# A change to a kernel

A Trainium2 kernel in raw Bass. Each change is traced through the code before it is run; then its result is given, and at the end why.

## The inputs

From the reference program:

~~~python
D_MODEL = 1024
BATCH = 1
SEQ = 256
DEPTH = 1
GRID_W = 64
CTX_LEN = 256
D_MIX = D_MODEL
CONV_CH = D_MIX // 2
CONV_WIDTH = 31
N_HEADS = 8
HEAD_DIM = (D_MIX - CONV_CH) // N_HEADS
ATTN_W = N_HEADS * HEAD_DIM
NA_ROWS = 8
NA_COLS = 16
QB_W = 16
KB_W = 32
N_EXPERTS = 16
D_EXPERT = 2048
EC_FACTOR = 2
N_MOD = 6
EPS = 1e-6
NEG_INF = -1e30
W_IN_COLS = 2 * CONV_CH + 3 * ATTN_W
DEPTH_2 = 2
CHUNK = 64
Q_BLOCK = 128
N_A_LAYERS = DEPTH_2 // 2
N_B_LAYERS = DEPTH_2 - N_A_LAYERS
NEG = -1e30
A_HEADS = 16
A_HEAD_DIM = D_MODEL // A_HEADS
IDX_HEADS = 8
IDX_DIM = 64
TOPK_MAX = 256
A_IN_COLS = A_HEADS * A_HEAD_DIM + 2 * A_HEAD_DIM + IDX_HEADS * IDX_DIM + IDX_DIM + IDX_HEADS
N_BUCKETS = 32
MAX_DISTANCE = 128
B_HEADS = 16
QK_NOPE = 64
QK_ROPE = 32
QK_DIM = QK_NOPE + QK_ROPE
V_DIM = 64
KV_LORA = 256
Q_LORA = 384
ROPE_THETA = 10000.0
D_FF = 4 * D_MODEL
_drawn_inputs = setup_inputs
def setup_inputs(seed=0):
    out = dict(first_inputs(seed))
    for name, value in second_inputs(seed + 1).items():
        if name != "x":
            out[name + "_2"] = value
    return out
def setup_inputs(seed=0):
    import zlib
    import numpy as np
    out = dict(_drawn_inputs(seed))
    spreads = {}
    factors = {'norm_mix_g': 3.491,
     'conv_b': 2.843,
     'conv_ln_g': 3.9,
     'conv_ln_b': 3.824,
     'rpb': 5.154,
     'norm_ffn_g': 2.805,
     'a_q_norm_2': 8.0,
     'a_k_norm_2': 8.0,
     'kv_norm_2': 8.0,
     'kv_lora_norm_2': 8.0,
     'k_norm_2': 8.0,
     'b_attn_norm_2': 8.0,
     'b_q_lora_norm_2': 8.0,
     'b_q_norm_2': 8.0}
    for name, (base, spread) in spreads.items():
        noise = np.random.default_rng([zlib.crc32(name.encode()), seed]).standard_normal(out[name].shape)
        drawn = base * np.exp(spread * noise) if base else spread * noise
        out[name] = jnp.asarray(drawn.astype(out[name].dtype))
    for name, factor in factors.items():
        out[name] = (out[name] * factor).astype(out[name].dtype)
    return out
~~~

## The kernel

This version passes the check below. Parts that the changes do not touch are left out, as marked.

~~~python
from contextlib import ExitStack
import numpy as np
import concourse.bass as bass
from concourse import mybir
F32 = mybir.dt.float32
F32R = mybir.dt.float32r
ALU = mybir.AluOpType
ACT = mybir.ActivationFunctionType
AX = mybir.AxisListType.X
P = 128
T = 256
NT = T // P
D = 1024
KD = D // P
# ... lines 15 to 17 left out
GRID_W = 64
# ... lines 19 to 22 left out
NA_ROWS, NA_COLS = 8, 16
HD = 64
RPB_R, RPB_C = 2 * NA_ROWS - 1, 2 * NA_COLS - 1
# ... lines 26 to 30 left out
HEADS = 16
IDX_HEADS = 8
N_TOP = T // 4
A_COLS = 1736
A_K, A_V, A_QI, A_KI, A_WI = 1024, 1088, 1152, 1664, 1728
N_BUCKETS = 32
REL = 2 * T - 1
QK_NOPE, QK_ROPE, QK_DIM = 64, 32, 96
# ... lines 39 to 46 left out
C_ID, C_TRI, C_ONE, C_IOTA, C_COL, C_CHK, C_COS, C_SIN, C_REV, C_CHR, C_END = (
    0, 128, 256, 384, 416, 480, 608, 672, 736, 864, 992)
V_C, V_CC, V_MIX, V_FFN, V_A, V_KV, V_B, V_MLP = 0, 8, 16, 24, 32, 40, 48, 56
V_CB, V_LG, V_LB, V_KVL, V_QL, V_AQ, V_AK, V_KN, V_QN, V_END = 72, 76, 80, 84, 86, 89, 90, 91, 92, 93
def constants():
# ... lines 52 to 59 left out
    first = np.clip(qc - NA_COLS // 2, 0, GRID_W - NA_COLS)
# ... lines 61 to 73 left out
    half, exact = N_BUCKETS // 2, N_BUCKETS // 4
# ... lines 75 to 83 left out
        self.fills, self.signals, self.at, self.last, self.marks = [0] * 8, [0] * 8, {}, 7, {}
    def add(self, name, chunk=None, among=range(8)):
# ... lines 86 to 88 left out
        self.last = b
# ... lines 90 to 96 left out
    def filled(self, name):
        b, _, n, chunk = self.at[name]
        return (self.full[b], n) if chunk is None else (self.chunk_used, chunk + 1)
    def fill_sem(self, name):
        return self.full[self.at[name][0]]
    def drain_sem(self, name):
        return self.free[self.at[name][0]]
    def wait_free(self, eng, name):
        b, n, _, _ = self.at[name]
        if n:
            eng.wait_ge(self.free[b], n)
# ... lines 108 to 113 left out
        self.eng, self.sem, self.n, self.turn = eng, sem, 0, 0
# ... lines 115 to 122 left out
def two_blocks(nc, I, out, rel_scratch):
    ctx = ExitStack()
    with ctx:
        def sb(name, shape, dtype=F32, scope=ctx):
            return scope.enter_context(nc.sbuf_tensor(name, shape, dtype))
        sems = {}
        def sem(name):
            if name not in sems:
                sems[name] = ctx.enter_context(nc.semaphore(name))
            return sems[name]
        REGIONS = {"ring": [SLOTS, SLOT], "xn": [NT, D], "feat": [4096], "big": [6144], "mid": [4096], "low": [4096],
                   "prob": [2048]}
        with ExitStack() as overlay:
            ring, xn, feat, big, mid, low, prob = (sb(n, [P] + w, scope=overlay) for n, w in REGIONS.items())
# ... lines 137 to 140 left out
        vT = sb("vT", [P, V_END])
        modT = sb("modT", [P, 3, 4, 4, 2])
        cw = sb("cw", [P, 4, TAPS])
        sc = sb("sc", [P, KD, 32])
        A1 = sb("A1", [P, 2, KD])
        A2 = sb("A2", [P, KD])
        B2 = sb("B2", [P, KD])
        AB2 = sb("AB2", [P, 2, KD])
        wr = sb("wr", [P, KD, N_EXP])
# ... lines 150 to 152 left out
        bank = [ctx.enter_context(nc.psum_tensor(f"bank{b}", [P, 512], F32)) for b in range(8)]
        def cut(region, at, *shape):
            n = int(np.prod(shape))
            v = region[:, at:at + n]
            if len(shape) == 2:
                v = v.rearrange("p (a b) -> p a b", a=shape[0])
            if len(shape) == 3:
                v = v.rearrange("p (a b c) -> p a b c", a=shape[0], b=shape[1])
            return v
# ... lines 162 to 165 left out
        ident, tri, ones, reverse, chkmask_r = (con[:, c:c + P] for c in (C_ID, C_TRI, C_ONE, C_REV, C_CHR))
        iota, colmask, chkmask = con[:, C_IOTA:C_IOTA + CAP], con[:, C_COL:C_COL + GRID_W], con[:, C_CHK:C_CHK + P]
        eps, warm = stat(1), stat(1)
        ctxt = cut(low, 0, NT, D)
        sg = cut(low, 2048, 4, T)
        acc = cut(low, 3072, 4, T)
        ytm = cut(low, 2048, NT, CONV_CH)
        g1bc, g2y = cut(low, 0, D), low[:, 1024:1536]
        mixT = cut(feat, 0, KD, T)
        bias = cut(big, 0, NT, NA_HEADS, T)
        vpad = cut(big, 4096, 4, T + 2 * PAD)
# ... lines 177 to 181 left out
        xnf = xn[:, :, :].rearrange("p t d -> p (t d)")
        qT1 = cut(xnf, 0, 4, T)
        kT1 = cut(mid, 0, 4, 512)
        v1 = cut(mid, 2048, 4, 512)
        browf = brow[:, :, :].rearrange("p a b -> p (a b)")
        pexp = [browf[:, 512 * i:512 * i + 512] for i in range(3)]
        pT = [cut(prob, 512 * i, 4, P) for i in range(4)]
        tmp = low[:, 1536:2048]
        G, Gw, gfin = cut(big, 4096, NT, 512), cut(big, 5120, NT, 512), cut(prob, 0, D)
        sgx, xsT, hid, hidT = low[:, 1536:2048], cut(low, 2048, KD, CAP), low[:, 2304:2816], cut(low, 2816, 4, P)
        S4, gst, ysb = low[:, 3328:3584], cut(low, 3584, NT, 4, CAP), prob[:, 1024:1536]
        affT, work16 = low[0:N_EXP, 3840:4096], prob[0:N_EXP, 1536:1792]
        hA = cut(prob, 0, KD, T)
        def parts(region, at, *shape):
            n = int(np.prod(shape))
            return tuple(cut(region, at + i * n, *shape) for i in range(2))
        hA2 = parts(feat_r, 0, KD, T)
        hx = [parts(feat_r, 0, KD, T), (cut(low_r, 0, KD, T), cut(mid_r, 2048, KD, T))]
        strips = cut(big, 0, HEADS, 384)
# ... lines 201 to 208 stand in the diff
        ckr, dq = cut(xnf, 0, NT, KV_LORA + QK_ROPE), cut(xnf, 576, NT, Q_LORA)
        ckvT, dqT = parts(low_r, 0, 2, T), parts(low_r, 1024, 3, T)
        kv = cut(mid, 0, NT, HEADS, 2 * HD)
        K3, Q3 = cut(big, 0, NT, HEADS, QK_DIM), cut(big, 3072, NT, HEADS, QK_DIM)
        q_squares, k_squares = cut(browf, 0, NT, HEADS // 2, QK_DIM), cut(prob, 0, NT * HEADS, QK_NOPE)
        kT3, qT3 = cut(low, 0, HEADS, T), cut(feat, 0, HEADS, T)
        boT = parts(big_r, 0, KD, T)
        bo = cut(xnf, 0, NT, D)
# ... lines 217 to 222 left out
        def chunk(src):
            chunks.append(src)
# ... lines 225 to 229 left out
        for i, name in enumerate("agqkv"):
# ... lines 231 to 246 left out
        ukv_c = chunk(cols(I["w_ukv_2"], 0, HEADS * 2 * HD))
# ... lines 248 to 299 left out
        banks = Banks([sem(f"bank_full{b}") for b in range(8)], [sem(f"bank_free{b}") for b in range(8)], chunk_used)
        def group(*names, chunk=None, among=range(8)):
            for i, name in enumerate(names):
                banks.add(name, chunk if i == len(names) - 1 else None, among)
        group("cvec", "vT")
# ... lines 305 to 319 left out
        def attention_groups(pre, n, among=range(8), beside={}):
            group(f"{pre}S0", f"{pre}S1", among=among)
            for i in range(n + 1):
# ... lines 323 to 326 left out
                if i:
                    group(f"{pre}O{i - 1}", among=among)
# ... lines 329 to 345 left out
        group(*(f"hT{i}" for i in range(4)), among=range(6))
        for i in range(2):
            group(f"pa{i}0", f"pa{i}1", chunk=pa_c[i])
        banks.mark("score")
        SCORE = bank[7]
# ... lines 351 to 357 stand in the diff
        group("q2T0", "q2T1", among=unscored)
        def pair_groups(pre, beside={}):
            group(f"{pre}S0", f"{pre}S1")
            for i in range(N_AT + 2):
                if i + 2 < N_AT:
# ... lines 363 to 365 left out
                if 0 < i <= N_AT:
                    group(f"{pre}O{i - 1}")
# ... lines 368 to 382 left out
            group(*(f"uq{t}{2 * n + m}" for t in range(NT) for m in range(2)), chunk=uq_c[n])
        group(*(f"k3T{i}" for i in range(8)), *(f"q3T{i}" for i in range(8)))
        pair_groups("la")
        out_groups("bo", wo3)
        group(*(f"m1T{i}" for i in range(4)))
# ... lines 388 to 401 stand in the diff
        in_parts += ["ckvT", "dqT0", "dqT1"] + [f"m1T{i}" for i in range(4)]
        pool_split = [pa_c[3]] + wo2 + first_mlp[0:1] + wo3 + first_mlp[1:2]
        def hi_out(name):
            return sem("hi_out"), in_parts.index(name) + 1
        def local_step(i):
# ... lines 407 to 409 left out
        def na_out(i):
            t, h = i // 8, i % 8
            p0 = HD * (h % 2)
            return (mixT[p0:p0 + HD, 4 + h // 2, t * P:(t + 1) * P][:, ::-1], bk(f"naO{i}")[p0:p0 + HD, 0:P])
        def drained(name):
            b, n, _, _ = banks.at[name]
            return banks.free[b], n + 1
        def bk(name):
            return bank[banks.bank(name)]
# ... lines 419 to 429 left out
        hs = [stat(NT * HEADS) for _ in range(3)]
        wis = stat(NT * IDX_HEADS).rearrange("p (t h) -> p t h", t=NT)
# ... lines 432 to 435 left out
        def _(sp):
            def stream(n, src, reuse=0, turn=0):
                if last_user(n, slot(n)):
                    sp.wait_ge(chunk_used, last_user(n, slot(n)) + turn)
                sp.dma_start(held_as(n, src), src).then_inc(slot_full[slot(n)], 16)
# ... lines 441 to 483 left out
        def _(pool):
# ... lines 485 to 495 left out
            def bias_rows(qr):
                for h in range(NA_HEADS):
                    p0 = GRID_W * (1 - qr % 2)
                    src = bass.AP(rpb.tensor, (h * RPB_R + NA_ROWS - 1 - qr) * RPB_C + NA_COLS - GRID_W,
                                  [[1, GRID_W], [RPB_C, T // GRID_W], [1, GRID_W]])
                    dst = bias[p0:p0 + GRID_W, qr // 2, h, :].rearrange("p (r c) -> p r c", c=GRID_W)
                    pool.dma_start(dst, src).then_inc(sem("ld_bias"), 16)
            for half in range(2):
                cs = slice(SLOT // 2 * half, SLOT // 2 * (half + 1))
# ... lines 505 to 511 left out
            for qr in range(4):
                bias_rows(qr)
            pool.wait_ge(*banks.filled("lg"))
            gf = I["norm_final_g"].rearrange("(a d) -> a d", a=1)
            pool.dma_start(gfin, gf.to_broadcast([P, D])).then_inc(sem("ld_gfin"), 16)
            pool.wait_ge(sem("xf"), NT)
# ... lines 518 to 523 stand in the diff
                for part in range(8):
                    cs = slice(width * part, width * (part + 1))
                    last = pool.tensor_tensor(low_part(n, 8 * width)[:, cs], loaded(n, 8 * width)[:, cs],
                                              high(n, 8 * width)[:, cs].bitcast(F32), ALU.subtract)
                last.then_inc(sem("w_low_pool"), 1)
            def heads_scaled(i):
                at, n = A_CUTS[i][0], NT * HEADS // 2
                pool.wait_ge(sem("q_scale"), i - 1)
                for t in range(NT):
                    h3 = pa[:, t, at:at + 512].rearrange("p (h d) -> p h d", d=HD)
                    r = hs[2][:, n * (i - 2) + t * 8:n * (i - 2) + (t + 1) * 8]
                    last = pool.tensor_tensor(h3, h3, r.unsqueeze(2).to_broadcast([P, 8, HD]), ALU.mult)
                last.then_inc(sem("q_normed"), 1)
            pool.wait_ge(sem("dup"), 1)
# ... lines 538 to 549 left out
        def _(act):
            link = Link(act, sem("act_order"))
            def rows(v, src, r):
                act.dma_start(v_rows[v:v + r, :], src.rearrange("(r c) -> r c", c=P)).then_inc(sem("ld_rows"), 16)
# ... lines 554 to 566 left out
            for v, name in ((V_AQ, "a_q_norm_2"), (V_AK, "a_k_norm_2")):
                for half in range(2):
                    act.dma_start(v_rows[v:v + 1, HD * half:HD * (half + 1)], I[name]).then_inc(sem("ld_rows"), 16)
# ... lines 570 to 579 left out
            def rms(name, src, junk, width, ready=None):
# ... lines 581 to 591 left out
            act.activation(sc[:, :, 0:2].rearrange("p k w -> p w k"),
                           vT[:, 0:2 * KD].rearrange("p (w k) -> p w k", w=2), ACT.Silu).then_inc(sem("silu_c"), 1)
# ... lines 594 to 630 left out
            for dst, src in ((kn_bc, I["k_norm_2"].rearrange("(a d) -> a d", a=1)), (qn_bc, I["b_q_norm_2"])):
                act.dma_start(dst[:, :], src[:, QK_NOPE:].to_broadcast([P, QK_ROPE])).then_inc(sem("ld_kn"), 16)
# ... lines 633 to 639 left out
            for i in range(2):
                act.wait_ge(*banks.filled(f"q{i}"))
                act.activation(qT1[:, 2 * i:2 * i + 2, :].rearrange("p a (t b) -> p (a t) b", t=NT)[:, :, ::-1],
                               bk(f"q{i}")[:, :].rearrange("p (a b) -> p a b", a=4), ACT.Copy, scale=HD ** -0.5).then_inc(banks.drain_sem(f"q{i}"), 1)
# ... lines 644 to 652 left out
            def attend(pre, step, out, signal, last_exp=None):
                def exp(i):
                    _, n, heads = step(i)
# ... lines 656 to 660 left out
                def output(i):
                    dst, src = out(i)
                    act.wait_ge(*banks.filled(f"{pre}O{i}"))
                    act.activation(dst, src, ACT.Copy).then_inc(signal(i), 1)
                exp(0)
                for i in range(N_AT):
# ... lines 667 to 670 left out
                    _, n, heads = step(i)
                    n = heads * n // P
                    act.wait_ge(*banks.filled(f"{pre}T{i}"))
                    act.activation(pT[i % 4][:, 0:n, :], bk(f"{pre}T{i}")[:, 0:n * P].rearrange("p (a b) -> p a b", a=n),
                                   ACT.Copy).then_inc(banks.drain_sem(f"{pre}T{i}"), 1)
# ... lines 676 to 678 left out
            def attend_pairs(pre, parts_out, between=None):
                def exp(i):
                    _, n, heads = tile_step(i)
# ... lines 682 to 686 left out
                def high_out(j):
                    rows, tokens = pair_rows(j)
                    act.wait_ge(*banks.filled(f"{pre}X{j}"))
                    act.activation(parts_out[0][:, rows, tokens],
                                   bk(f"{pre}X{j}")[:, 0:T].rearrange("p (a b) -> p a b", a=2), ACT.Copy).then_inc(sem(pre + "_hi"), 1)
                exp(0)
                for i in range(N_AT):
# ... lines 694 to 697 left out
                    act.activation(pT[i % 4][:, 0:n, :], bk(f"{pre}T{i}")[:, 0:n * P].rearrange("p (a b) -> p a b", a=n),
                                   ACT.Copy).then_inc(banks.drain_sem(f"{pre}T{i}"), 1)
# ... lines 700 to 774 left out
            def project_out(i):
                a, b = A_CUTS[i]
                act.wait_ge(*banks.filled(f"pa{i}1"))
                act.activation(pa[:, 1, a:b], bk(f"pa{i}1")[:, 0:b - a], ACT.Copy).then_inc(banks.drain_sem(f"pa{i}1"), 1)
            def head_rms(name, n, scale, count):
                act.wait_ge(sem(name + "_ss"), count)
                act.activation(hs[1][:, 0:n], hs[0][:, 0:n], ACT.Sqrt, bias=eps, scale=scale)\
                    .then_inc(sem(name + "_root"), 1)
            def query_squares(i, tiles=range(NT)):
                at = A_CUTS[i][0]
                for t in tiles:
                    act.wait_ge(*banks.filled(f"pa{i}{t}"))
                    act.activation(pa[:, t, at:at + 512], bk(f"pa{i}{t}")[:, :], ACT.Copy)
                    act.activation(squares[:, i - 2, t, :], bk(f"pa{i}{t}")[:, :], ACT.Square)\
                        .then_inc(banks.drain_sem(f"pa{i}{t}"), 1)
            def query_root(i):
                act.wait_ge(sem("q_ss"), i - 1)
                n = NT * HEADS // 2
                cs = slice(n * (i - 2), n * (i - 1))
                act.activation(hs[1][:, cs], hs[0][:, cs], ACT.Sqrt, bias=eps, scale=1.0 / HD).then_inc(sem("q_root"), 1)
            project_out(0)
            project_out(1)
# ... lines 797 to 802 stand in the diff
                    weights_high(wo2[0])
                    query_squares(2, [1])
                    query_root(2)
                act.wait_ge(*banks.filled(f"ix{g}"))
                if g >= 2:
                    act.wait_ge(sem("ix_used"), g - 1)
                act.activation(rel2[g % 2], bk(f"ix{g}")[:, :], ACT.Relu, scale=HD ** -0.5)\
                    .then_inc(banks.drain_sem(f"ix{g}"), 1)
            query_squares(3)
            def queries_out(pair):
                for i in pair:
                    act.wait_ge(*banks.filled(f"q2T{i}"))
                    act.activation(qT2[:, 2 * i:2 * i + 2, :], bk(f"q2T{i}")[:, :].rearrange("p (a b) -> p a b", a=2), ACT.Copy,
                                   scale=vT[:, V_AQ:V_AQ + 1]).then_inc(banks.drain_sem(f"q2T{i}"), 1)
# ... lines 817 to 833 left out
            for name, dst, v in (("bT", hkv, V_KV), ("bTq", hb, V_B)):
                for i in range(4):
# ... lines 836 to 838 left out
                    for k in (2 * i, 2 * i + 1):
                        last = act.activation(dst[0][:, k, :], bk(f"bT{i}")[:, (k % 2) * T:(k % 2 + 1) * T], ACT.Copy,
                                              scale=vT[:, v + k:v + k + 1])
                    last.then_inc(sem("hi_out"), 1)
            weights_high(ukv_c)
            def latents_high(name, dst, v, k0, nk):
                act.wait_ge(*banks.filled(name))
                for k in range(nk):
                    last = act.activation(dst[0][:, k0 + k, :], bk(name)[:, k * T:(k + 1) * T], ACT.Copy,
                                          scale=vT[:, v + k0 + k:v + k0 + k + 1])
                last.then_inc(sem("hi_out"), 1)
            rms("rkv", ckr, cut(prob, 0, NT, KV_LORA), KV_LORA, lambda t: [drained(f"ckr{t}")])
            ss_kr = norms["rkr"][0]
            for t in range(NT):
                last = act.activation(cut(prob, 1300, NT, QK_ROPE)[:, t, :], ckr[:, t, KV_LORA:], ACT.Square,
# ... lines 854 to 857 left out
            rms("rq", dq, cut(prob, 512, NT, Q_LORA), Q_LORA, lambda t: [drained(f"dq{t}")])
            weights_high(uq_c[1])
            for n in range(4):
                act.wait_ge(*banks.filled(f"ukv1{n}"))
                act.activation(kv[:, 1, 4 * n:4 * n + 4, :], bk(f"ukv1{n}")[:, :].rearrange("p (a b) -> p a b", a=4),
                               ACT.Copy).then_inc(banks.drain_sem(f"ukv1{n}"), 1)
# ... lines 864 to 866 left out
            for half in range(2):
                if half:
                    act.wait_ge(sem("q3_ss"), half)
                for t in range(NT):
                    for m in range(2):
                        g, h = f"uq{t}{2 * half + m}", 8 * half + 4 * m
                        src = bk(g)[:, 0:4 * QK_DIM].rearrange("p (a b) -> p a b", a=4)
                        act.wait_ge(*banks.filled(g))
                        act.activation(Q3[:, t, h:h + 4, :], src, ACT.Copy)
                        act.activation(q_squares[:, t, 4 * m:4 * m + 4, :], src, ACT.Square).then_inc(banks.drain_sem(g), 1)
# ... lines 877 to 879 left out
            def heads_out(name, dst, v, pairs):
                for i in pairs:
                    act.wait_ge(*banks.filled(f"{name}{i}"))
                    act.activation(dst[0:QK_DIM, 2 * i:2 * i + 2, :],
                                   bk(f"{name}{i}")[0:QK_DIM, :].rearrange("p (a b) -> p a b", a=2), ACT.Copy,
                                   scale=vT[0:QK_DIM, v:v + 1]).then_inc(banks.drain_sem(f"{name}{i}"), 1)
# ... lines 886 to 894 left out
        def _(pe):
# ... lines 896 to 900 left out
            def end(ins, name):
                ins.then_inc(chunk_used if banks.at[name][3] is not None else banks.fill_sem(name), 1)
# ... lines 903 to 1016 left out
            def attend(pre, step, scores, outputs, between=None):
                def score_group(i):
                    banks.wait_free(pe, f"{pre}S{i}")
                    _, n, heads = step(i)
# ... lines 1021 to 1026 left out
                for i in range(N_AT + 1):
                    if i + 2 < N_AT:
                        score_group(i + 2)
                    if i < N_AT:
                        _, n, heads = step(i)
# ... lines 1032 to 1036 left out
                    if i:
                        pe.wait_ge(*drained(f"{pre}T{i - 1}"))
                        banks.wait_free(pe, f"{pre}O{i - 1}")
# ... lines 1040 to 1042 left out
            def attend_pairs(pre, scores, outputs, token_out, order, between=None):
# ... lines 1044 to 1046 left out
                def turn_out(j):
                    rows, tokens = pair_rows(j)
                    t = j // 4
                    pe.wait_ge(*drained(f"{pre}O{8 * t + rows.stop - 1}"))
# ... lines 1051 to 1057 left out
                for i in range(N_AT + 2):
# ... lines 1059 to 1067 left out
                    if 0 < i <= N_AT:
                        pe.wait_ge(*drained(f"{pre}T{i - 1}"))
                        banks.wait_free(pe, f"{pre}O{i - 1}")
# ... lines 1071 to 1080 left out
            def na_scores(i, _):
                h, p0 = i % 8, HD * (i % 2)
# ... lines 1083 to 1129 left out
            for t in range(NT):
                for d in range(2):
                    pe.matmul(SUM[2 * t + d][:, :], ident, x[:, t, 512 * d:512 * d + 512], start=True, stop=False,
                              skip_group_check=True)
# ... lines 1134 to 1166 left out
            def expert(e, first, turn):
                for k in range(KD):
                    for t in range(NT):
                        last = pe.matmul(MISC[:, k * CAP:(k + 1) * CAP],
                                         xn[:, t, 2 * P * (k // 2) + k % 2:2 * P * (k // 2 + 1):2],
                                         G[:, t, bass.ds(e * CAP, CAP)], start=(t == 0), stop=(t == NT - 1),
                                         skip_group_check=True)
                last.then_inc(sem("ex_gather"), 1)
                pe.wait_ge(sem("ex_stage"), e + 1)
                for t in range(NT):
                    last = pe.transpose(TURN[:, t * P:(t + 1) * P],
                                        gst[:, t, :, :].rearrange("p a b -> p (a b)"), ident)
                last.then_inc(sem("ex_turn_s"), 1)
                pe.wait_ge(sem("ex_tokens"), e + 1)
                for i in range(8):
                    n = first + i
                    need(n, turn)
                    for kk in range(2):
                        k = 2 * (i % 4) + kk
                        for j in range(4):
                            last = pe.matmul((GATE if i < 4 else UP)[32 * j:32 * j + 32, :], xsT[:, k, :],
                                             held(n, 2)[:, kk, 512 * j:512 * j + 512], start=(k == 0), stop=(k == KD - 1))
# ... lines 1189 to 1191 left out
                for c in range(4):
                    last = pe.transpose(TURN[:, c * P:(c + 1) * P], hid[:, c::4], ident)
                last.then_inc(sem("ex_turn_h"), 1)
                pe.wait_ge(sem("ex_hidT"), e + 1)
                for j in range(4):
                    n = first + 8 + j
# ... lines 1198 to 1206 left out
                for t in range(NT):
                    for d in range(2):
                        last = pe.matmul(SUM[2 * t + d][:, :], S4[64 * d:64 * d + 64, t * P:(t + 1) * P],
                                         ysb[64 * d:64 * d + 64, :], start=False, stop=False, skip_group_check=True)
# ... lines 1211 to 1216 left out
            def project(i, tiles=range(NT)):
                a, b = A_CUTS[i]
                need_split(pa_c[i])
                for t in tiles:
                    token_major_split(f"pa{i}{t}", hA2, split_as(pa_c[i], KD, b - a), t * P, b - a)
# ... lines 1222 to 1224 left out
            for i in range(2):
                for t in range(NT):
                    pe.wait_ge(*drained(f"pa{i}{t}"))
            turn_tokens(pa[:, :, A_QI:A_KI], "qiT", 2, reverse)
            banks.wait_free(pe, "wi")
            for t in range(NT):
                last = pe.matmul(bk("wi")[:, t * IDX_HEADS:(t + 1) * IDX_HEADS], reverse, pa[:, t, A_WI:A_WI + IDX_HEADS],
# ... lines 1232 to 1262 stand in the diff
                              selm_r[:, t, 0:n].unsqueeze(1).to_broadcast([P, 2, n]),
                              start=False, stop=True, skip_group_check=True), f"saS{i}")
            project(2, [1])
            project(3)
            def turn_queries(half):
                pe.wait_ge(sem("q_normed"), half + 1)
                for i in (2 * half, 2 * half + 1):
                    banks.wait_free(pe, f"q2T{i}")
                    for k in (2 * i, 2 * i + 1):
                        for t in range(NT):
                            c = (k % 2) * T + t * P
                            last = pe.transpose(bk(f"q2T{i}")[:, c:c + P], pa[:, t, k * P:(k + 1) * P], reverse)
# ... lines 1275 to 1280 stand in the diff
                if i == LATE_QUERIES:
                    turn_queries(1)
            attend_pairs("sa", sa_scores, sa_values, pa, reverse, sa_between)
            def out_product(names, cs, hT, pre):
                for t in range(NT):
                    for j in range(4 * t, 4 * t + 4):
                        pe.wait_ge(*drained(f"{pre}X{j}"))
                    for n, c in enumerate(cs):
                        need_split(c)
                        token_major_split(f"{names}{t}{n}", hT, split_as(c, KD, 512), t * P, 512)
            out_product("ao", wo2, hA2, "sa")
            def mlp(layer):
                n0 = 2 * N_FC * layer
                def up(c, turn=0, turn_n=0):
                    n = mlp_chunk(layer, c, False)
                    need_split(n, turn_n)
                    for m in range(4):
                        if m % 2 == 0 and n0 + 2 * c + m // 2 > 1:
                            pe.wait_ge(sem("ml_relu"), n0 + 2 * c + m // 2 - 1 + turn)
                        for k in range(KD):
                            last = split_product(bank[m // 2][:, (m % 2) * T:(m % 2 + 1) * T],
                                                 [w[:, k, m * P:(m + 1) * P] for w in split_as(n, KD, FC)],
                                                 [h[:, k, :] for h in hA2], k == 0, k == KD - 1)
# ... lines 1304 to 1332 left out
            for c, name, hT, width in ((dkv_c, "ckr", hkv, KV_LORA + QK_ROPE), (dq_c, "dq", hb, Q_LORA)):
                pe.wait_ge(*((sem("kv_lo"), 4) if name == "ckr" else drained("bT3")))
                need_split(c)
                for t in range(NT):
                    token_major_split(f"{name}{t}", hT, split_as(c, KD, width), t * P, width)
# ... lines 1338 to 1371 left out
            def la_scores(i):
                t, n, _ = tile_step(i)
                for h in range(2):
                    hh = head_at(i, h)
# ... lines 1376 to 1390 left out
        def _(dve):
            link = Link(dve, sem("dve_order"))
            def split(ap, a):
                return ap.rearrange("p (a b) -> p a b", a=a)
# ... lines 1395 to 1430 left out
            dve.tensor_copy(vT[:, 0:V_MIX], bk("cvec")[:, 0:V_MIX]).then_inc(banks.drain_sem("cvec"), 1)
            dve.wait_ge(*banks.filled("vT"))
            dve.tensor_copy(vT[:, V_MIX:], bk("vT")[:, V_MIX:V_END]).then_inc(banks.drain_sem("vT"), 1)
            dve.wait_ge(*drained("vT"))
# ... lines 1435 to 1445 left out
            def mod_columns(r):
                dve.wait_ge(*banks.filled(f"modT{r}"))
                src = bk(f"modT{r}")[:, :].rearrange("p (c j g) -> p c j g", c=4, j=4)[:, :, :, 0:2]
                dve.tensor_copy(modT[:, r, :, :, :], src).then_inc(banks.drain_sem(f"modT{r}"), 1)
# ... lines 1450 to 1458 left out
            dve.tensor_copy(cw[:, :, :], split(bk("cw")[:, :], 4)[:, :, 0:TAPS]).then_inc(banks.drain_sem("cw"), 1)
# ... lines 1460 to 1486 left out
            dve.wait_ge(*drained("vT"))
# ... lines 1488 to 1538 left out
            for t in range(NT):
                v = bias[:, t, :, :].rearrange("p h (r c) -> p (h r) c", c=GRID_W)
                last = dve.tensor_tensor(v, v, colmask.unsqueeze(1).to_broadcast([P, 32, GRID_W]), ALU.add)
            link(last)
            def attend(pre, step, add_biases, out=None, between=None):
                def maxima(i):
                    _, n, heads = step(i)
                    s = split(bk(f"{pre}S{i}")[:, 0:heads * n], heads)
                    dve.wait_ge(*banks.filled(f"{pre}S{i}"))
                    add_biases(i, s)
                    dve.tensor_reduce(at_m[:, i % 4, 0:heads], s, AX, ALU.max, negate=True).then_inc(sem(pre + "_max"), 1)
                def probabilities(i):
                    _, n, heads = step(i)
                    dve.wait_ge(*drained(f"{pre}S{i}"))
                    r = at_r[:, i % 4, 0:heads]
                    link(dve.reciprocal(r, at_s[:, i % 4, 0:heads]))
                    for h in range(heads):
# ... lines 1556 to 1558 left out
                def low_outputs(i):
                    dve.wait_ge(sem(pre + "_hi"), i + 1)
                    hi, src = out(i, 0)
                    dve.tensor_tensor(out(i, 1)[0], src, hi.bitcast(F32), ALU.subtract).then_inc(banks.drain_sem(f"{pre}O{i}"), 1)
# ... lines 1563 to 1574 left out
            def attend_pairs(pre, add_biases, token_out, parts_out, between=None):
                def maxima(i):
                    _, n, _ = tile_step(i)
                    s = split(bk(f"{pre}S{i}")[:, 0:2 * n], 2)
                    dve.wait_ge(*banks.filled(f"{pre}S{i}"))
                    add_biases(i, s)
                    dve.tensor_reduce(at_m[:, i % 4, :], s, AX, ALU.max, negate=True).then_inc(sem(pre + "_max"), 1)
                def output(i):
                    dve.wait_ge(*drained(f"{pre}S{i}"))
# ... lines 1584 to 1591 stand in the diff
                    dve.wait_ge(sem(pre + "_hi"), j + 1)
                    dve.tensor_tensor(parts_out[1][:, rows, tokens], split(bk(f"{pre}X{j}")[:, 0:T], 2),
                                      parts_out[0][:, rows, tokens].bitcast(F32), ALU.subtract)\
                        .then_inc(banks.drain_sem(f"{pre}X{j}"), 1)
                maxima(0)
# ... lines 1597 to 1656 left out
            dve.tensor_reduce(lg_m, split(bk("lg")[:, 0:NT * N_EXP], NT), AX, ALU.max, negate=True).then_inc(sem("lg_max"), 1)
            dve.wait_ge(*drained("lg"))
            link(dve.reciprocal(lg_r, lg_s))
            dve.tensor_tensor(aff, aff, lg_r.unsqueeze(2).to_broadcast([P, NT, N_EXP]), ALU.mult).then_inc(sem("aff"), 1)
# ... lines 1661 to 1667 left out
            def take_largest(values, rest, m8, rounds):
                for r in rounds:
                    src = rest if r else values
# ... lines 1671 to 1678 left out
            dve.tensor_copy(mk, split(bk("mkT")[:, 0:NT * N_EXP], NT)).then_inc(banks.drain_sem("mkT"), 1)
            dve.wait_ge(*drained("mkT"))
            dve.wait_ge(*banks.filled("pos"))
            dve.tensor_tensor(posm, split(bk("pos")[:, 0:NT * N_EXP], NT), mk, ALU.mult).then_inc(banks.drain_sem("pos"), 1)
            dve.wait_ge(*drained("pos"))
            link(dve.scalar_tensor_tensor(out=posm, in0=posm, scalar=-1.0, in1=mk, op0=ALU.add, op1=ALU.add))
            for t in range(NT):
                g3 = split(G[:, t, :], N_EXP)
                link(dve.tensor_tensor(g3, iota.unsqueeze(1).to_broadcast([P, N_EXP, CAP]),
                                       posm[:, t, :].unsqueeze(2).to_broadcast([P, N_EXP, CAP]), ALU.is_equal))
                last = dve.tensor_tensor(split(Gw[:, t, :], N_EXP), g3, aff[:, t, :].unsqueeze(2).to_broadcast([P, N_EXP, CAP]),
# ... lines 1690 to 1693 left out
            with dve.Fori(0, N_EXP) as e:
                link.turn = e * 1
                dve.tensor_copy(gst, Gw[:, :, bass.ds(e * CAP, CAP)].unsqueeze(2).to_broadcast([P, NT, 4, CAP]))\
                    .then_inc(sem("ex_stage"), 1)
                dve.wait_ge(sem("ex_gather"), e + 1)
                link(dve.tensor_tensor(xsT, split(MISC[:, 0:T], KD), AB2[:, 0, :].unsqueeze(2).to_broadcast([P, KD, CAP]), ALU.mult))
                dve.tensor_tensor(xsT, xsT, AB2[:, 1, :].unsqueeze(2).to_broadcast([P, KD, CAP]), ALU.add)\
# ... lines 1701 to 1707 left out
                dve.tensor_copy(hidT, split(TURN[:, :], 4)).then_inc(sem("ex_hidT"), 1)
# ... lines 1709 to 1717 left out
            for t in range(NT):
                dve.wait_ge(sem("rf_root"), t + 1)
                link(dve.reciprocal(rr[:, t:t + 1], rs[:, t:t + 1]))
                for d in range(2):
                    cs = slice(512 * d, 512 * d + 512)
# ... lines 1723 to 1731 left out
            def project_out(i):
                a, b = A_CUTS[i]
                dve.wait_ge(*banks.filled(f"pa{i}0"))
                dve.tensor_copy(pa[:, 0, a:b], bk(f"pa{i}0")[:, 0:b - a]).then_inc(banks.drain_sem(f"pa{i}0"), 1)
                for t in range(NT):
                    dve.wait_ge(*drained(f"pa{i}{t}"))
            def key_norm():
                view = pa[:, :, A_K:A_K + HD]
                k2 = prob[:, 0:NT * HD]
                link(dve.tensor_tensor(split(k2, NT), view, view, ALU.mult))
# ... lines 1742 to 1748 stand in the diff
                for t in range(NT):
                    dve.wait_ge(*drained(f"pa{i}{t}"))
                dve.tensor_reduce(hs[0][:, cs], squares[:, i - 2, :, :].rearrange("p t (h d) -> p (t h) d", d=HD), AX, ALU.add)\
                    .then_inc(sem("q_ss"), 1)
            def query_scale(i):
                n = NT * HEADS // 2
                cs = slice(n * (i - 2), n * (i - 1))
                dve.wait_ge(sem("q_root"), i - 1)
# ... lines 1757 to 1775 stand in the diff
                dve.wait_ge(*drained(f"ix{g}"))
                for j, h in enumerate(heads):
                    r, w, s = rel2[g % 2][:, j * n:(j + 1) * n], wis[:, t, h:h + 1], SCORE[:, 0:n]
                    if h == 0:
                        last = dve.tensor_scalar(s, r, w, None, ALU.mult)
                    else:
                        last = dve.scalar_tensor_tensor(out=score[:, 0:n] if h == IDX_HEADS - 1 else s, in0=r, scalar=w, in1=s,
                                                        op0=ALU.mult, op1=ALU.add)
                    if j < len(heads) - 1:
                        link(last)
                last.then_inc(sem("ix_used"), 1)
                dve.wait_ge(sem("ix_used"), g + 1)
# ... lines 1788 to 1817 left out
            def sa_bias(i, s):
                t, n, _ = tile_step(i)
                link(dve.tensor_tensor(s, s, strips[:, pair_heads(i), P * (1 - t):P * (1 - t) + n], ALU.add))
            attend_pairs("sa", sa_bias, pa, hA2, sa_between)
# ... lines 1822 to 1832 left out
            def mlp(layer, done, norm=None):
# ... lines 1834 to 1842 left out
                first = first_mlp[layer]
# ... lines 1844 to 1945 left out
            for part in range(2):
# ... lines 1947 to 1960 left out
                def heads(v, n):
# ... lines 1962 to 1999 left out
~~~

## The check

Each version is built for the chip and then run in the instruction-level simulator with its race detector on. The run must end, and the outputs must be finite and agree with the reference within bounds. A version can fail by a data race, a semaphore race, a deadlock, NaN or inf, wrong values, a read of memory that it has not written, or a refusal by the build. The simulator fills memory that was never written with NaN and refuses most reads of bytes that still belong to an earlier tile. The race detector takes semaphore waits and drains, with what follows from them, as order. Queue order serves between TensorE's matmuls and transposes, except in the row-tile case below; on another engine it does not order a compute instruction's write after an earlier compute instruction's read, whatever the distance. It also counts as data races, when nothing orders them, two engines on one PSUM bank and 32-partition quadrant, reads included; two matmuls from different row tiles of one tiling mode into one bank and quadrant; and two Pool instructions in which different Q7 cores both read or both write the same 16 partitions, the cores being counted from each operand's start partition. A wait on an engine's compute instruction covers its earlier compute instructions. Most reads of SBUF or PSUM bytes last written under another tensor's name are refused, padding included.

## Change 1, to the kernel above

~~~diff
--- before.py
+++ after.py
@@ -201,8 +201,9 @@
         mask_r = xn_r[:, 0, 0:P]
         squares = cut(prob, 0, 2, NT, 512)
         pa, selm_r = cut(mid, 0, NT, A_COLS), cut(mid_r, 3472, NT, T)
-        qT2, qiT, kT2, kiT = cut(low, 0, KD, T), cut(low, 2048, 4, T), low[:, 3072:3328], low[:, 3328:3584]
-        kdup, kidup = cut(low, 3584, NT, P), cut(low, 3840, NT, P)
+        qT2, qiT = cut(low, 0, KD, T), cut(low, 2048, 4, T)
+        kpad, kipad = cut(low, 3072, NT, 3 * HD), cut(low, 3456, NT, 3 * HD)
+        kT2, kiT = cut(xnf, 512, 2, T), cut(xnf, 1536, 2, T)
         rel2 = [browf[:, 512 * i:512 * (i + 1)] for i in range(2)]
         score, work = xnf[:, 1024:1280], xnf[:, 1280:1536]
         hkv, hb = parts(feat_r, 0, KD, T), parts(mid_r, 0, KD, T)
@@ -351,7 +352,7 @@
         unscored = range(7)
         group("pa20", among=unscored)
         held_back = banks.bank("pa20")
-        group("qiT0", "qiT1", "wi", "kkT", "ix0", "ix1", "ix2", "ix3", "ix4", "ix5",
+        group("qiT0", "qiT1", "wi", "kiT", "kT", "ix0", "ix1", "ix2", "ix3", "ix4", "ix5",
               among=[b for b in unscored if b != held_back])
         group("pa21", chunk=pa_c[2], among=unscored)
         group("pa30", "pa31", chunk=pa_c[3], among=unscored)
@@ -388,14 +389,12 @@
         banks.mark("mlp1")
         def index_group(g):
             if g < 2:
-                return 0, P, range(g, IDX_HEADS, 2)
-            first = 4 * ((g - 2) // 2) + g % 2
-            return 1, T, (first, first + 2)
+                return 0, P, range(4 * g, 4 * g + 4)
+            return 1, T, range(2 * (g - 2), 2 * (g - 2) + 2)
         def pair_heads(i):
-            first = 4 * (i % 8 // 2) + i % 2
-            return slice(first, first + 3, 2)
+            return slice(2 * (i % 8), 2 * (i % 8) + 2)
         def head_at(i, h):
-            return pair_heads(i).start + 2 * h
+            return pair_heads(i).start + h
         def pair_rows(j):
             return slice(2 * (j % 4), 2 * (j % 4) + 2), slice(P * (j // 4), P * (j // 4 + 1))
         in_parts = [f"{g}{i}" for g, n in (("hT", 4), ("m0T", 4), ("bT", 4), ("bTq", 4)) for i in range(n)]
@@ -518,6 +517,7 @@
             pool.wait_ge(sem("rel_saved"), 16)
             pool.dma_start(strips, bass.AP(rel_scratch.tensor, 0, [[1, P], [REL, HEADS], [1, 384]]))\
                 .then_inc(sem("ld_strips"), 16)
+            pool.memset(low[:, 3072:3840], 0.0).then_inc(sem("pad_cleared"), 1)
             def split_low(n):
                 width = width_of(n) // 8
                 pool.wait_ge(sem("w_high"), split_no(n) + 1)
@@ -797,6 +797,8 @@
             head_rms("qk", NT, 1.0 / HD, 1)
             act.activation(mask_r, ident, ACT.Copy, scale=NEG).then_inc(sem("mask_r"), 1)
             weights_high(pa_c[3])
+            act.wait_ge(*banks.filled("kiT"))
+            act.activation(kiT, bk("kiT")[:, :].rearrange("p (a b) -> p a b", a=2), ACT.Copy).then_inc(banks.drain_sem("kiT"), 1)
             for g in range(6):
                 if g == 4:
                     query_squares(2, [0])
@@ -1232,31 +1234,31 @@
                                  start=True, stop=True)
             end(last, "wi")
             pe.wait_ge(sem("dup"), 1)
-            banks.wait_free(pe, "kkT")
-            for j, src in enumerate((kdup, kidup)):
-                for t in range(NT):
-                    last = pe.transpose(bk("kkT")[:, j * T + t * P:j * T + (t + 1) * P], src[:, t, :], ident)
-            end(last, "kkT")
-            pe.wait_ge(*drained("kkT"))
+            for name, src in (("kiT", kipad), ("kT", kpad)):
+                banks.wait_free(pe, name)
+                for half in range(2):
+                    for t in range(NT):
+                        last = pe.transpose(bk(name)[:, half * T + t * P:half * T + (t + 1) * P],
+                                            src[:, t, HD * (1 - half):HD * (3 - half)], ident)
+                end(last, name)
+            pe.wait_ge(*drained("kiT"))
             pe.wait_ge(*drained("qiT1"))
             for g in range(6):
                 t, n, heads = index_group(g)
                 banks.wait_free(pe, f"ix{g}")
-                for j, h in enumerate(heads):
-                    p0 = HD * (h % 2)
-                    last = pe.matmul(bk(f"ix{g}")[:, j * n:(j + 1) * n], qiT[p0:p0 + HD, h // 2, t * P:(t + 1) * P],
-                                     kiT[p0:p0 + HD, 0:n], start=True, stop=True)
+                for j in range(0, len(heads), 2):
+                    last = pe.matmul(bk(f"ix{g}")[:, j * n:(j + 2) * n], qiT[:, heads[j] // 2, t * P:(t + 1) * P],
+                                     kiT[:, :, 0:n], start=True, stop=True)
                 end(last, f"ix{g}")
             def sa_scores(i):
                 t, n, _ = tile_step(i)
                 s = bk(f"saS{i}")
+                if i == 0:
+                    pe.wait_ge(*drained("kT"))
                 if i in (0, 4):
                     pe.wait_ge(*drained(f"q2T{i // 2 + 1}"))
-                for h in range(2):
-                    hh = head_at(i, h)
-                    p0 = HD * (hh % 2)
-                    pe.matmul(s[:, h * n:(h + 1) * n], qT2[p0:p0 + HD, hh // 2, t * P:(t + 1) * P], kT2[p0:p0 + HD, 0:n],
-                              start=(h == 0), stop=False, skip_group_check=True)
+                pe.matmul(s[:, 0:2 * n], qT2[:, i % 8, t * P:(t + 1) * P], kT2[:, :, 0:n], start=True, stop=False,
+                          skip_group_check=True)
                 if i % 8 == 0:
                     pe.wait_ge(sem("selected"), t + 1)
                 end(pe.matmul(s[:, 0:2 * n].rearrange("p (a b) -> p a b", a=2), mask_r,
@@ -1275,6 +1277,7 @@
                     end(last, f"q2T{i}")
             turn_queries(0)
             pe.wait_ge(sem("mask_r"), 1)
+            pe.wait_ge(sem("ix_used"), 6)
             def sa_values(i, h, b):
                 return pa[:, b, A_V:A_V + HD]
             def sa_between(i):
@@ -1584,8 +1587,7 @@
                     link(dve.reciprocal(at_r[:, i % 4, :], at_s[:, i % 4, :]))
                     dve.wait_ge(*banks.filled(f"{pre}O{i}"))
                     first = HD * head_at(i, 0)
-                    heads = token_out[:, i // 8, first:first + 3 * HD].rearrange("p (h d) -> p h d", d=HD)[:, ::2, :]
-                    dve.tensor_tensor(heads, split(bk(f"{pre}O{i}")[:, 0:2 * HD], 2),
+                    dve.tensor_tensor(split(token_out[:, i // 8, first:first + 2 * HD], 2), split(bk(f"{pre}O{i}")[:, 0:2 * HD], 2),
                                       at_r[:, i % 4, :].unsqueeze(2).to_broadcast([P, 2, HD]), ALU.mult)                        .then_inc(banks.drain_sem(f"{pre}O{i}"), 1)
                 def low_out(j):
                     rows, tokens = pair_rows(j)
@@ -1742,7 +1744,9 @@
                 dve.tensor_reduce(hs[0][:, 0:NT], split(k2, NT), AX, ALU.add).then_inc(sem("qk_ss"), 1)
                 dve.wait_ge(sem("qk_root"), 1)
                 link(dve.reciprocal(hs[2][:, 0:NT], hs[1][:, 0:NT]))
-                return dve.tensor_tensor(view, view, hs[2][:, 0:NT].unsqueeze(2).to_broadcast([P, NT, HD]), ALU.mult)
+                dve.wait_ge(sem("pad_cleared"), 1)
+                return dve.tensor_tensor(kpad[:, :, HD:2 * HD], view, hs[2][:, 0:NT].unsqueeze(2).to_broadcast([P, NT, HD]),
+                                         ALU.mult)
             def query_sums(i):
                 n = NT * HEADS // 2
                 cs = slice(n * (i - 2), n * (i - 1))
@@ -1757,19 +1761,17 @@
                 dve.reciprocal(hs[2][:, cs], hs[1][:, cs]).then_inc(sem("q_scale"), 1)
             project_out(0)
             project_out(1)
-            link(key_norm())
-            for half in range(2):
-                dve.tensor_copy(kdup[:, :, HD * half:HD * half + HD], pa[:, :, A_K:A_K + HD])
-                last = dve.tensor_copy(kidup[:, :, HD * half:HD * half + HD], pa[:, :, A_KI:A_KI + HD])
-            last.then_inc(sem("dup"), 1)
+            dve.wait_ge(sem("pad_cleared"), 1)
+            dve.tensor_copy(kipad[:, :, HD:2 * HD], pa[:, :, A_KI:A_KI + HD])
+            key_norm().then_inc(sem("dup"), 1)
             plain("qiT", qiT, 2)
             dve.wait_ge(*banks.filled("wi"))
             dve.tensor_scalar(wis, split(bk("wi")[:, 0:NT * IDX_HEADS], NT), IDX_HEADS ** -0.5, None, ALU.mult)\
                 .then_inc(banks.drain_sem("wi"), 1)
             dve.wait_ge(*drained("wi"))
-            dve.wait_ge(*banks.filled("kkT"))
-            dve.tensor_scalar(kT2, bk("kkT")[:, 0:T], vT[:, V_AK:V_AK + 1], None, ALU.mult)
-            dve.tensor_copy(kiT, bk("kkT")[:, T:2 * T]).then_inc(banks.drain_sem("kkT"), 1)
+            dve.wait_ge(*banks.filled("kT"))
+            dve.tensor_scalar(kT2, split(bk("kT")[:, :], 2), vT[:, V_AK:V_AK + 1], None, ALU.mult)\
+                .then_inc(banks.drain_sem("kT"), 1)
             banks.wait_all_free(dve, "score", [7])
             def index_sum(g):
                 t, n, heads = index_group(g)
~~~

### Trace

**Step 1. Inventory, in diff order.**
- Views: `kdup`/`kidup` become `kpad` (low 3072:3456) and `kipad` (low 3456:3840), each [P,2,192]. `kT2` moves to xnf 512:1024 and `kiT` to xnf 1536:2048, each [P,2,256].
- Banks: `kkT` is split into `kiT` and `kT`, one more group, so the banks of the groups after it, up to `m0T3`, rotate by one.
- Heads: `index_group`, `pair_heads` and `head_at` become adjacent heads.
- Pool: memset of low 3072:3840, increments `pad_cleared`.
- ACT: drains `kiT` before the index loop.
- PE: eight transposes of padded keys; scores with K=128; waits on `kT` and on `ix_used` 6.
- DVE: contiguous `token_out`; `key_norm` writes `kpad`; `kipad` copy; `dup` moved; `kT` drained by DVE.

**Step 2. Geometry of the pads.** `cut(low, 3072, NT, 3 * HD)` takes 384 elements, up to 3456; `kipad` ends at 3840. The memset covers exactly 768. Each row is [zeros 64 | key 64 | zeros 64]. For half 0 the source is columns 64:192, so the transpose puts the key on partitions 0-63 and zeros on 64-127. For half 1 the source is 0:128, giving zeros then the key. Outputs go to `half*T + t*P`: 0, 128, 256, 384. All 512 columns are filled.

**Step 3. Do the K=128 products give the right heads?** `qiT[:, h//2]` has the even head on partitions 0-63 and the odd one on 64-127. Against `kiT[:, 0, :]` only the even head survives, against `kiT[:, 1, :]` only the odd. g=0: heads 0..3, n=128, j=0 writes 0:256 and j=2 writes 256:512. g=1: heads 4..7. g=2: heads 0,1 with n=256, one product into 0:512. g=5: heads 6,7. The order in columns is the order of `heads`, which `index_sum` slices by `j*n`. Head 0 is in g=0 and g=2, so `h == 0` starts the sum; head 7 ends it in g=1 and g=5. The values agree.

**Step 4. Output shape.** The output `bk(...)[:, j*n:(j+2)*n]` is 2-D while `kiT[:, :, 0:n]` is 3-D; the mask product rearranges its output to 3-D. The element counts match (256 or 512, one bank), and the streamed order is the same. Whether the builder demands equal ranks is shown nowhere, and the Trainium skill does not say. A small residue stays here.

**Step 5. Who owned low 3072:3840 before the memset?** `gst`, `S4`, `hidT` and `affT` of the expert loop. Pool has executed `pool.wait_ge(sem("xf"), NT)`, and the `xf` increments belong to the final layer-one result, after the expert sums. The first block's `hx` parts in low stop at 2048. The new memset is placed before `pool.wait_ge(sem("dup"), 1)`, so `pad_cleared` does not depend on `dup`.

**Step 6. Pad writes and reads.** DVE waits `pad_cleared` 1 before the `kipad` copy and again before `kpad`. The last operation increments `dup`, which covers the earlier copy. PE waits `dup`. Pool, DVE and PE all use the name `low`, so neither NaN nor a foreign name is met.

**Step 7. The removed `link(key_norm())`.** `key_norm` reads `hs[2][:, 0:2]`; `query_scale(2)` later rewrites it on the same engine. Is that write after read ordered? `dup` → PE transposes → `kiT` filled → ACT → `query_root(2)` → `q_root` → DVE. Yes. The squares buffer over `k2` in prob is ordered by `qk_ss`, which ACT awaited in `head_rms`.

**Step 8. New homes in xnf.** `mask_r` holds 0:128, `score` 1024:1280, `work` 1280:1536; 512:1024 and 1536:2048 are disjoint from them. Earlier contents are the normalized tokens, read by PE for `hT`. ACT writes after `kiT` is filled and DVE after `kT` is filled, both later PE instructions. Reads are under `xn` as well. The later `bo` in xnf comes after the sa phase.

**Step 9. Gain and operands.** DVE `tensor_scalar` reads one PSUM input plus the `vT` pointer scalar and writes SBUF; legal. `V_AK` is loaded on both 64-row halves, and zeros stay zero. ACT reads PSUM and writes SBUF, legal.

**Step 10. Can PE, ACT and DVE wait in a ring?** PE fills `kiT`, then `kT` without ACT. ACT needs only `dup`, hence `pad_cleared` and `qk_root`, which ACT gives before its new wait. DVE waits for `kT`, then goes on. With six banks in turn, ix1 reuses qiT0's, ix4 `kiT`'s and ix5 `kT`'s; all have drains. ACT's wait on `pa21` inside the loop needs a bank other than ix5's; the chooser's lines 86 to 88 are left out, but `self.last = b` points to a rotation that moves on.

**Step 11. Bank 7.** SCORE is not a tracked group. After the rotation a `saS` group may land on bank 7 early. `pe.wait_ge(sem("ix_used"), 6)` stands before the sa attention; the increment of g=5 is the last SCORE access. Could it hang? DVE would have to run `index_sum(5)` inside its `sa_between`. Those lines are left out. ACT's g=5 relu needs `ix_used` 4 only and needs `pa21`, filled by PE before this wait. `q_normed` 1 is also reached earlier. No printed ring appears.

**Step 12. sa_scores.** i=0 waits for `q2T1`, covering qT2 blocks 0..3; i=4 waits for `q2T3`. Block `i % 8` is 0 for i=0, 3 for i=3, 4 for i=4 and 7 for i=15. One start=True product of 2n columns, then the mask accumulates over the same columns. The K=128 form leaves no row-tile pair in a bank.

**Step 13. Pair order elsewhere.** Output of pair i goes to columns 128i of the tile. `turn_out` for rows 0,1 needs heads 0..3, pairs 0 and 1, and waits for `O{8t+1}`: still right. `strips[:, pair_heads(i)]` gives two adjacent heads in the order of the scores. `la_scores` calls `head_at`; its waits are left out, but two consecutive pairs still cover the same four heads.

**Step 14. Weighing.** No printed line yields a fault. The riskiest new access is the sa scores on bank 7, closed by the wait on `ix_used` 6, with a residual chance of a hang in the unseen DVE order. The rank difference in step 4 and hidden effects of the bank rotation come next. The forecast is that the version passes.

Verdict before the run: it passes the check (chance of passing: 73 in 100).

### Result

The version passed the check. It also gave the right result on a Trainium2 chip.

## Why change 1 passed

A near version failed with a data race:

~~~text
PsumBankConflict: PSUM bank conflict (core 0): PE WRITE(bank7) and the earlier DVE READ(bank7) both use PSUM bank 7, partitions 0-31, and nothing orders them: the earlier instruction is DVE instruction #483 and engine PE is only synchronized with DVE instructions through #479.
[cut]
~~~

From that version to this one:

~~~diff
--- before.py
+++ after.py
@@ -1278,4 +1278,5 @@
             turn_queries(0)
             pe.wait_ge(sem("mask_r"), 1)
+            pe.wait_ge(sem("ix_used"), 6)
             def sa_values(i, h, b):
                 return pa[:, b, A_V:A_V + HD]
~~~

The place most likely to break is bank 7. `SCORE = bank[7]` is not a group, so `wait_free` does not guard its last use by the DVE. The unprinted `pair_groups("sa")` call draws on `group(f"{pre}S0", f"{pre}S1")`, which carries no `among`, and splitting `kkT` into `kiT` and `kT` adds one group that likely moves the rotation.

The near version lacked only `pe.wait_ge(sem("ix_used"), 6)`. Its message has a PE write to bank 7 with PE synchronized through DVE #479, while the earlier DVE read is #483. The read is likely the last `scalar_tensor_tensor` over `SCORE`, and the write likely an early attention product. The wait on `selected` does not help: it asks for `t + 1` only at `i % 8 == 0`, so for 1 until i=8, and DVE raises 1 before `index_sum(2)`.

The sixth increment comes after g=5, whose head 7 reads `SCORE` last, and each sum waits `ix_used` g+1. The added wait therefore puts every `SCORE` access before the attention products. The rule comes from the message and the PSUM page alike: two engines on one bank and quadrant need an order. Which attention group takes bank 7 is not printed.

The trace in hindsight. The forecast was right. Step 11 decided it: it named bank 7, the missing tracking and the closing wait, with the right count of 6. Its "DVE would have to run `index_sum(5)` inside its `sa_between`" was a guess on left-out lines. The pass shows only that DVE reaches the sixth increment without any product behind the PE wait, so the feared hang is absent. The recounts in steps 2, 3, 10 and 12 hold. Step 5 wrongly lists `affT` among the earlier owners of low 3072:3840: it is `low[0:N_EXP, 3840:4096]` and begins where the memset ends. The slip does no harm, since `hidT`, `S4` and `gst` are the expert-loop buffers in that range. Steps 5 (owner of `xf`), 10 (bank chooser) and 13 (`la` waits) also rested partly on unseen lines. The result settles the rank doubt of step 4 and the rotation doubt, and the chip gave the right result too.

To carry over. When a change adds or splits a PSUM group in a rotating allocator, find each bank used outside it, and check that the next engine to write that bank waits for the last outside access, before its first product rather than midway.
